# A change to a kernel

A Trainium2 kernel in Tile. Each change is traced through the code before it is run; then its result is given, and at the end why.

## The inputs

From the reference program:

~~~python
D_MODEL = 1024
BATCH = 1
SEQ = 256
DEPTH = 2
N_META = 16
CHUNK = 128
PAD = CHUNK
ROPE_THETA = 10000.0
EPS = 1e-6
LB_FLOOR = 1e-30
RET_HEADS = 4
RET_DK = 128
RET_DV = 256
HG_HEADS = 8
HG_DK = 128
HG_DV = 128
DA_HEADS = 8
DA_DH = 64
DA_DV = 2 * DA_DH
N_BRANCH = 3
BRANCH_WIDTH = 1024
D_FF = 2816
CONV_W = 3
Q_BLOCK = 128
MASK_VALUE = -1e30
RET_QK_W = RET_HEADS * RET_DK
RET_V_W = RET_HEADS * RET_DV
HG_K_W = HG_HEADS * HG_DK
HG_V_W = HG_HEADS * HG_DV
DA_QK_W = DA_HEADS * 2 * DA_DH
DA_V_W = DA_HEADS * DA_DV
IN_SPLITS = (RET_QK_W, RET_QK_W, RET_V_W, RET_V_W, HG_K_W, HG_K_W, HG_V_W, HG_V_W, DA_QK_W, DA_QK_W, DA_V_W, N_BRANCH * D_MODEL)
IN_WIDTH = sum(IN_SPLITS)
F32 = jnp.float32
kernel_name = 'hybrid_retention_hgrn2_diffattn_block'
_drawn_inputs = setup_inputs
def setup_inputs(seed: int = 0) -> dict:
    key = jax.random.key(seed)
    ks = jax.random.split(key, 16)
    def nrm(k, shape, scale):
        return jax.random.normal(k, shape, F32) * scale
    return {
        'x': nrm(ks[0], (BATCH, SEQ, D_MODEL), 1.0),
        'meta': nrm(ks[1], (N_META, D_MODEL), 1.0),
        'norm_mix_g': 1.0 + nrm(ks[2], (DEPTH, D_MODEL), 0.02),
        'w_in': nrm(ks[3], (DEPTH, D_MODEL, IN_WIDTH), D_MODEL ** -0.5),
        'w_branch': nrm(ks[4], (DEPTH, N_BRANCH, BRANCH_WIDTH, D_MODEL), BRANCH_WIDTH ** -0.5),
        'w_out': nrm(ks[5], (DEPTH, D_MODEL, D_MODEL), D_MODEL ** -0.5),
        'hg_lb': nrm(ks[6], (DEPTH, HG_K_W), 0.1),
        'da_lambda': nrm(ks[7], (DEPTH, 4, DA_DH), 0.1),
        'da_subln_g': 1.0 + nrm(ks[8], (DEPTH, DA_DV), 0.02),
        'norm_ffn_g': 1.0 + nrm(ks[9], (DEPTH, D_MODEL), 0.02),
        'w_ffn_in': nrm(ks[10], (DEPTH, D_MODEL, 2 * D_FF), D_MODEL ** -0.5),
        'ffn_conv_w': nrm(ks[11], (DEPTH, CONV_W, 2 * D_FF), CONV_W ** -0.5),
        'ffn_conv_b': nrm(ks[12], (DEPTH, 2 * D_FF), 0.01),
        'w_ffn_out': nrm(ks[13], (DEPTH, D_FF, D_MODEL), D_FF ** -0.5),
        'norm_final_g': 1.0 + nrm(ks[14], (D_MODEL,), 0.02),
    }
def setup_inputs(seed=0):
    import zlib
    import numpy as np
    out = dict(_drawn_inputs(seed))
    spreads = {}
    factors = {'da_subln_g': 4.753,
     'norm_ffn_g': 2.723,
     'ffn_conv_b': 5.683,
     'norm_final_g': 8.311,
     'hg_lb': 8.0}
    for name, (base, spread) in spreads.items():
        noise = np.random.default_rng([zlib.crc32(name.encode()), seed]).standard_normal(out[name].shape)
        drawn = base * np.exp(spread * noise) if base else spread * noise
        out[name] = __import__('jax').numpy.asarray(drawn.astype(out[name].dtype))
    for name, factor in factors.items():
        out[name] = (out[name] * factor).astype(out[name].dtype)
    return out
~~~

## The kernel

This version passes the check below. Parts that the changes do not touch are left out, as marked.

~~~python
import bisect
import heapq
import math
from contextlib import ExitStack
import numpy as np
import concourse.bass as bass
import concourse.tile as tile
from concourse import mybir
F32 = mybir.dt.float32
F32R = mybir.dt.float32r
U8 = mybir.dt.uint8
AF = mybir.ActivationFunctionType
ALU = mybir.AluOpType
PSUM = bass.MemoryType.PSUM
ADD, SUB, MUL = ALU.add, ALU.subtract, ALU.mult
P = 128
DEPTH = 2
META = 16
SEQ = 256
T = META + SEQ
D = 1024
KD = D // P
FF = 2816
FK = FF // P
EPS = 1e-6
THETA = 10000.0
RET_HEADS, RET_DK = 4, 128
DA_DH = 64
MASKED = -1e30
LEVELS = (64, 32, 16, 8, 4, 2, 1)
TAIL = T - 2 * P
BANK = 512
CHUNK_TILES = 8
SLOTS = 14
LEAD = 6.0
MARGIN = 12.0
EARLY = 12.0
DEFER = 4
WARM = 11
MARKS = "+!*"
LATE = 3
BASE = {"rq": 0, "rk": 4, "rv": 8, "rg": 16, "hq": 24, "hf": 32, "hi": 40, "hg": 48,
        "dq": 56, "dk": 64, "dv": 72, "m0": 80, "m1": 88, "m2": 96}
def _pairs(name, lo, hi):
    return [(name, j) for j in range(lo, hi)]
ORDER = (
# ... lines 47 to 64 left out
    + [("*b2", 0), ("!da", 0)]
    + _pairs("m2", 0, 4) + _pairs("b2", 0, 4) + _pairs("wo", 0, 4) + _pairs("fi", 0, 22)
    + _pairs("fo", 0, 4)
)
def _ktiles(name):
    return FK if name == "fo" else KD
def _turns(li):
    pairs = [x for x in ORDER if x[0][0] not in MARKS]
    if li == DEPTH - 1:
        pairs = [x for x in pairs if x[0] != "fo"]
# ... lines 75 to 88 left out
STREAM = sum(2 * _ktiles(n) for n, _ in ORDER if n[0] not in MARKS)
def _rope_perm(d):
    out = []
    for q in range(d // 32):
        out += list(range(16 * q, 16 * q + 16))
        out += list(range(d // 2 + 16 * q, d // 2 + 16 * q + 16))
    return np.array(out)
def _columns(name, tile_):
    c = np.arange(tile_ * P, (tile_ + 1) * P)
    if name in ("rq", "rk"):
        return c[_rope_perm(128)]
    if name in ("dq", "dk"):
        p = _rope_perm(64)
        return c[np.concatenate([p, 64 + p])]
    return c
def _stream(w_in, w_branch, w_out, w_ffn_in, w_ffn_out):
    out = np.empty((DEPTH, STREAM, P, P), np.float32)
    for li in range(DEPTH):
        tiles = sum(_turns(li), [])
        for i, (name, j, k, f) in enumerate(tiles):
# ... lines 109 to 112 left out
            elif name == "wo":
                w, cols = w_out[li], _columns(name, 2 * j + f)
            elif name == "fi":
                w, cols = w_ffn_in[li], _columns(name, j + f * FK)
            else:
# ... lines 118 to 122 left out
def _rope_tables(d, reps):
    f = np.float32
    inv = f(THETA) ** (-np.arange(0, d, 2, dtype=f) / f(d))
    ang = np.arange(T, dtype=f)[None, :] * inv[:, None].astype(f)
    cos, sin = np.cos(ang).astype(f), np.sin(ang).astype(f)
    perm = _rope_perm(d)
    c = np.concatenate([cos, cos])[perm]
    s = np.concatenate([-sin, sin])[perm]
    return np.tile(c, (reps, 1)), np.tile(s, (reps, 1))
C_COS_R, C_SIN_R, C_COS_D, C_SIN_D, C_MASK, C_IDENT, C_OWN, C_DECT, C_FIRST, C_SUM, C_MAP, C_END = \
    np.cumsum([0, T, T, T, T, T, P, P, P, 4 * META, 4 * META, 2]).tolist()
def _constants():
# ... lines 135 to 142 left out
    def decay(keys, queries):
        gap = (queries[None, :] - keys[:, None]).astype(f)
        d = np.exp(lg[None, :, None] * np.maximum(gap, 0)[:, None, :]) * f(RET_DK ** -0.5)
        return np.where(gap[:, None, :] >= 0, d, 0).astype(f)
# ... lines 147 to 149 left out
    for i in range(2 * RET_HEADS):
        rows = slice(i * TAIL, (i + 1) * TAIL)
        c[rows, C_DECT + i * TAIL : C_DECT + (i + 1) * TAIL] = inside[:, i % RET_HEADS]
    hd, m, q = k[:, None] // (2 * META), k[:, None] // META % 2, k[:, None] % META
    to, key = k[None, : 4 * META] // META, k[None, : 4 * META] % META
# ... lines 155 to 157 left out
    def level(s, keys, queries):
        q, key = np.arange(queries)[None, :], np.arange(keys)[:, None]
        return ((key // (2 * s) == q // s) & (key % (2 * s) < s)).astype(f)
    def odd(keys, queries):
        return (np.arange(keys)[:, None] == 2 * np.arange(queries)[None, :] + 1).astype(f)
    def even(keys, queries):
        return (np.arange(keys)[:, None] == np.arange(queries)[None, :] // 2 * 2).astype(f)
    lev = np.zeros((P, 2 * 64 + 192), f)
    block = [level(s, 32, 16) for s in LEVELS[2:6]] + [odd(32, 16), even(32, 32)]
    lev[:, :112] = np.tile(np.concatenate(block, axis=1), (4, 1))
# ... lines 168 to 170 left out
S_GM, S_GF, S_LB, S_SUB, S_CW, S_CB, S_LAM, S_END = np.cumsum(
    [0, DEPTH * KD, DEPTH * KD, DEPTH * 8, DEPTH, DEPTH * 3 * 2 * FK, DEPTH * 2 * FK,
     DEPTH * 4 * DA_DH]).tolist()
def _small(norm_mix_g, norm_ffn_g, hg_lb, da_subln_g, ffn_conv_w, ffn_conv_b,
           da_lambda):
    def feat(a):
        a = a.reshape(-1, a.shape[-1] // P, P)
        return a.transpose(2, 0, 1).reshape(P, -1)
    parts = [feat(norm_mix_g), feat(norm_ffn_g), feat(hg_lb), feat(da_subln_g),
             feat(ffn_conv_w), feat(ffn_conv_b),
             np.broadcast_to(da_lambda.reshape(1, -1), (P, da_lambda.size))]
    return np.ascontiguousarray(np.concatenate(parts, axis=1))
def _layout(x, meta, norm_mix_g, w_in, w_branch, w_out, hg_lb, da_lambda, da_subln_g,
            norm_ffn_g, w_ffn_in, ffn_conv_w, ffn_conv_b, w_ffn_out, norm_final_g):
    h = np.concatenate([meta, x[0]], axis=0).T.reshape(KD, P, T).transpose(1, 0, 2)
    c, dec, lev = _constants()
    return {
        "h": np.ascontiguousarray(h).reshape(P, KD * T),
        "w": _stream(w_in, w_branch, w_out, w_ffn_in, w_ffn_out),
        "small": _small(norm_mix_g, norm_ffn_g, hg_lb, da_subln_g, ffn_conv_w,
                        ffn_conv_b, da_lambda),
        "const": c, "dec": dec, "lev": lev,
        "gl": np.ascontiguousarray(np.broadcast_to(norm_final_g.reshape(1, D), (P, D))),
    }
class _Op:
    __slots__ = ("engine", "run", "cost", "key", "func", "tiles", "need", "after", "ready")
    def __init__(self, engine, run, cost, key, func):
        self.engine, self.run, self.cost, self.key, self.func = engine, run, cost, key, func
        self.tiles, self.need, self.after, self.ready = set(), 0, [], 0.0
class _Plan:
    CROSS = 0.4
    FREE = 0.5
    SWITCH = 1.3
    SETS = {AF.Exp: "le", AF.Ln: "le", AF.Silu: "silu", AF.Sigmoid: "sigmoid"}
    def __init__(self, tc):
        self.tc, self.nc = tc, tc.nc
        self.ops, self.seen, self.tag, self.room = [], {}, {}, {}
        self.key = 0.0
        self.group = None
        self.psum = set()
        self.main = []
    def tile(self, pool, shape, dtype, tag, bufs, name):
        t = pool.tile(shape, dtype, tag=tag, name=name, bufs=bufs)
        n = t.tensor.name
        self.seen[n] = []
        if tag in ("main", "bank", "acc"):
            self.psum.add(n)
        self.tag[n] = tag
        self.room[tag] = bufs
        return t
    def _span(self, ap):
        step = ap.ap[0][0]
        lo = ap.offset % step
        hi = lo + 1 + sum((n - 1) * abs(s) for s, n in ap.ap[1:])
        if ap.tensor.name in self.psum:
            lo, hi = lo // BANK * BANK, -(-hi // BANK) * BANK
        return ap.tensor.name, lo, hi
    def add(self, engine, run, cost, outs, ins, func=None):
        op = _Op(engine, run, cost, self.key, func)
        deps = set()
        for aps, write in ((ins, False), (outs, True)):
            for ap in aps:
                n, lo, hi = self._span(ap)
                if n not in self.seen:
                    continue
                op.tiles.add(n)
                keep = []
                for e in self.seen[n]:
                    if e[0] < hi and lo < e[1] and (write or e[3]):
                        deps.add(e[2])
                        if write and lo <= e[0] and e[1] <= hi:
                            continue
                    keep.append(e)
                keep.append((lo, hi, op, write))
                self.seen[n] = keep
        deps.discard(op)
        op.need = len(deps)
        for d in deps:
            d.after.append(op)
        self.ops.append(op)
        if self.group is not None:
            self.group.append(op)
        return op
    def hold(self, *tiles):
        for t in tiles:
            self.ops[-1].tiles.add(t.tensor.name)
    def queue(self, first, last):
        first.need += 1
        last.after.append(first)
    def in_turn(self, ops):
        taken, last = {}, {}
        for op in ops:
            for n in sorted(op.tiles):
                tag = self.tag[n]
                if n in taken:
                    self.queue(op, taken[n])
                    continue
                taken[n] = op
                if last.get(tag, op) is not op:
                    self.queue(op, last[tag])
                last[tag] = op
    def spread(self, ops, a, b):
        total = sum(o.cost + 0.25 for o in ops)
        at = 0.0
        for o in ops:
            o.key = a + (b - a) * at / total
            at += o.cost + 0.25
    def order(self):
        times, mains = [m.key for m in self.main], set(self.main)
        for op in self.ops:
            i = bisect.bisect_right(times, op.key - EARLY) - 1
            if i >= 0 and op not in mains:
                self.queue(op, self.main[i])
        left = {}
# ... lines 285 to 294 left out
        def push(op):
            nonlocal count
            count += 1
            heapq.heappush(later[op.engine], (op.ready, count, op))
# ... lines 299 to 301 left out
        def start(op, t):
            want = {}
            for n in op.tiles:
                if n not in held:
                    want[self.tag[n]] = want.get(self.tag[n], 0) + 1
            for tag, k in want.items():
                if len(free[tag]) < k:
                    return None
                t = max(t, sorted(free[tag])[k - 1])
            return t
        def rank(op):
            late = 8.0 if op.func in self.SETS and self.SETS[op.func] != tables else 0.0
            return op.key + late
        self.end = engines
        self.busy = {e: 0.0 for e in engines}
        todo = len(self.ops)
        while len(out) < todo:
            best = None
            for e, t0 in engines.items():
                while later[e] and later[e][0][0] <= t0:
                    _, c, op = heapq.heappop(later[e])
                    now[e].append((c, op))
                found = None
                for c, op in now[e]:
                    t = start(op, t0)
                    if t is not None and (found is None or (t, rank(op), c) < found[:3]):
                        found = (t, rank(op), c, op)
                if later[e]:
                    t1 = later[e][0][0]
                    if found is None or t1 < found[0]:
                        found = (t1, 0.0, -1, None)
                if found is not None and (best is None or found[0] < best[0]):
                    best = found + (e,)
            if best is None:
# ... lines 336 to 341 left out
            cost = op.cost
            if op.func in self.SETS and self.SETS[op.func] != tables:
                tables = self.SETS[op.func]
                cost += self.SWITCH
# ... lines 346 to 348 left out
            for n in op.tiles:
                if n not in held:
                    held.add(n)
                    f = free[self.tag[n]]
# ... lines 353 to 360 left out
            for o in op.after:
                o.need -= 1
                o.ready = max(o.ready, done + (self.CROSS if o.engine != e else 0.0))
                if o.need == 0:
                    push(o)
            if op.run is not None:
                out.append(op)
            else:
                todo -= 1
        return out
    def issue(self):
        order = [None] + self.order()
        with self.tc.manual_schedule():
            for op in order:
                if op is None:
                    self.nc.scalar.preload_act_table_set("natural_log_exp_and_others")
                else:
                    op.run()
class _Engine:
    def __init__(self, plan, engine, name, fixed, each):
        self.plan, self.engine, self.name, self.fixed, self.each = plan, engine, name, fixed, each
    def __getattr__(self, method):
        f = getattr(self.engine, method)
        def call(*args, **kw):
            aps = [(k, x) for k, x in list(enumerate(args)) + list(kw.items()) if isinstance(x, bass.AP)]
            outs = [x for k, x in aps if k in (0, "out", "accum_out")]
            ins = [x for k, x in aps if k not in (0, "out", "accum_out")]
            n = math.prod(outs[0].shape[1:])
            cost = self.fixed + self.each * n
            if self.name == "act":
                cost += 0.093 * (len(aps) - 2) - (0.043 if ins[0].tensor.name in self.plan.psum else 0.0)
            elif self.name == "pool" and method != "memset":
                cost += 1.6e-3 * n
            if method == "reciprocal":
# ... lines 395 to 397 left out
            elif method == "transpose":
                cost = 0.11
            elif method == "matmul" and args[1].dtype == F32R:
                cost = max(0.107, n / 2400 + 0.003)
            elif method == "matmul":
# ... lines 403 to 407 left out
class _Weights:
    def __init__(self, plan, pool, w, act, dve, sp):
        self.plan, self.pool, self.w = plan, pool, w
        self.act, self.dve, self.sp = act, dve, sp
        self.used = 0
    def next(self):
        c, i = divmod(self.used, CHUNK_TILES)
        self.used += 1
        if i == 0:
            due = self.plan.key
            shape = [P, CHUNK_TILES * P]
            raw = self.plan.tile(self.pool, shape, F32, "wraw", 3, f"wraw{c}")
            hi = self.plan.tile(self.pool, shape, F32R, "whi", 4, f"whi{c}")
            lo = self.plan.tile(self.pool, shape, F32R, "wlo", 4, f"wlo{c}")
            self.plan.key = due - LEAD
            pieces = 1 if c > 1 else 2
            for p in range(pieces):
                n = CHUNK_TILES * P // pieces
                cols = slice(p * n, (p + 1) * n)
                self.sp.dma_start(raw[:, cols], self.w[c][:, cols])
                self.act.activation(hi[:, cols], raw[:, cols], AF.Copy)
                self.dve.tensor_tensor(out=lo[:, cols], in0=raw[:, cols], in1=hi[:, cols].bitcast(F32), op=SUB)
            self.plan.key = due
            self.cut = hi, lo
        hi, lo = self.cut
        return hi[:, i * P : (i + 1) * P], lo[:, i * P : (i + 1) * P]
    def chunk(self):
        for _ in range(CHUNK_TILES):
            self.next()
        return self.cut
def build(tc, a, depth=DEPTH, probe=None):
    with ExitStack() as ctx:
        plan = _Plan(tc)
        _trace(ctx, tc, plan, a, depth, probe or {})
        plan.issue()
    return plan
def _trace(ctx, tc, plan, a, depth, probe):
    nc = tc.nc
    act = _Engine(plan, nc.scalar, "act", 0.094, 0.833e-3)
    dve = _Engine(plan, nc.vector, "dve", 0.068, 1.042e-3)
    pe = _Engine(plan, nc.tensor, "pe", 0.0, 4 / 2400)
    pool = _Engine(plan, nc.gpsimd, "pool", 0.04, 0.85e-3)
    sync = _Engine(plan, nc.sync, "sp", 0.06, 4 / 360e3)
    act_queue = _Engine(plan, nc.scalar, "act", 0.06, 0.0)
    cp = ctx.enter_context(tc.tile_pool(name="cp", bufs=1))
    wp = ctx.enter_context(tc.tile_pool(name="wp", bufs=3))
    sp = ctx.enter_context(tc.tile_pool(name="sp", bufs=SLOTS))
    gp = ctx.enter_context(tc.tile_pool(name="gp", bufs=3))
    tp = ctx.enter_context(tc.tile_pool(name="tp", bufs=2))
    mp = ctx.enter_context(tc.tile_pool(name="mp", bufs=2, space=PSUM))
    bp = ctx.enter_context(tc.tile_pool(name="bp", bufs=2, space=PSUM))
    weights = _Weights(plan, wp, a["w"], act, dve, sync)
    serial = [0]
    def new(pool_, shape, dt, tag, bufs, name):
        serial[0] += 1
        return plan.tile(pool_, shape, dt, tag, bufs, f"{name}_{serial[0]}")
    def fixed(shape, name, dt=F32):
        return new(cp, shape, dt, name, 1, name)
    def slot(name, dt=F32):
        return new(sp, [P, 4 * T], dt, "slot", SLOTS, name)
    def slot4(name, dt=F32):
        return slot(name, dt).rearrange("p (a t) -> p a t", a=4)
    def gate_tile(name):
        return new(gp, [P, KD, T], F32, "gate", 3, name)
    def temp(cols, tag, bufs=2):
        return new(tp, [P, cols], F32, tag, bufs, tag)
    def temp2(tag, bufs=2):
        return temp(2 * T, tag, bufs).rearrange("p (a t) -> p a t", a=2)
    def bank(name):
        return new(bp, [P, 512], F32, "bank", 2, name)
    def acc_bank(name):
        return new(bp, [P, 512], F32, "acc", 2, name)
    def tt(out, x, y, op):
        dve.tensor_tensor(out=out, in0=x, in1=y, op=op)
    def stt(out, x, s, y, op0, op1):
        dve.scalar_tensor_tensor(out=out, in0=x, scalar=s, in1=y, op0=op0, op1=op1)
    def ts(out, x, s1, s2, op0, op1=ALU.bypass):
        dve.tensor_scalar(out=out, in0=x, scalar1=s1, scalar2=s2, op0=op0, op1=op1)
    def pair(t, n=2):
        return t.unsqueeze(1).to_broadcast([t.shape[0], n, t.shape[1]])
    def note(name, t):
        if name in probe:
            sync.dma_start(probe[name], t)
    small = fixed([P, S_END], "small")
    fixed([P, KD], "pad")
    plan.key = -10.0
    sync.dma_start(small[:, :S_LB], a["small"][:, :S_LB])
    h = fixed([P, KD, T], "h")
    for k in range(0, KD, 2):
        plan.key = -9.0 if k == 0 else 1.4 * k - 7.0
        sync.dma_start(h[:, k : k + 2, :].rearrange("p a t -> p (a t)"), a["h"][:, k * T : (k + 2) * T])
    plan.key = 7.0 + EARLY
    sync.dma_start(small[:, S_LB:], a["small"][:, S_LB:])
    plan.key = 12.0 + EARLY
    const = fixed([P, C_END], "const")
    sync.dma_start(const, a["const"])
    ident = const[:, C_IDENT : C_IDENT + P]
    masks = fixed([P, 5 * 64], "masks", U8)
    lev = masks[:, : 2 * 64]
    inner = masks[:64, 2 * 64 :]
    lev_f = slot("levf")[:, : 5 * 64]
    sync.dma_start(lev_f, a["lev"])
    plan.key = 18.0 + EARLY
    dve.tensor_copy(masks, lev_f)
    plan.key = -5.0
    def ones(value, name):
        t = fixed([P, P], name)
        pool.memset(t, value)
        return t
    def ones_round(value, name):
        t = fixed([P, P], name, F32R)
        f = slot("ones")[:, :P]
        pool.memset(f, value)
        act.activation(t, f, AF.Copy)
        return t
    ones_d = ones(1.0 / D, "ones_d")
    plan.key = -9.5
    warm = bank("warm")
    for _ in range(WARM):
        pe.matmul(warm[:, :P], ones_d, ones_d, start=True, stop=True)
    plan.key = -5.0
    ones_r = ones_round(1.0 / 256, "ones_r")
    ones_h = ones_round(1.0 / 128, "ones_h")
    eps = fixed([P, 1], "eps")
    pool.memset(eps, EPS)
    xs = [[fixed([P, KD // 2, T], f"x{n}{i}", F32R) for n in "hl"] for i in range(3)]
    def x_tile(k, folded):
        return tuple(t[:, k % 4, :] for t in xs[1 if k >= 4 else 2 if folded else 0])
    rstd = fixed([P, T], "rstd")
    lbp, keep, floor = (fixed([P, DEPTH, 8], n) for n in ("lbp", "keep", "floor"))
    nlam, subg, fmap = (fixed([P, DEPTH], n) for n in ("nlam", "subg", "fmap"))
    def lambda_init(li):
        return 0.8 - 0.6 * math.exp(-0.3 * li)
    def parameters():
        raw = small[:, S_LB : S_LB + 16].rearrange("p (l k) -> p l k", l=DEPTH)
        mx, sm = temp(8, "p8"), temp(8, "p8")
        e = temp(16, "p16", 1).rearrange("p (l k) -> p l k", l=DEPTH)
        tt(mx, raw[:, 0], raw[:, 1], ALU.max)
        tt(e, raw, pair(mx), SUB)
        act.activation(e, e, AF.Exp)
        tt(sm, e[:, 0], e[:, 1], ADD)
        dve.reciprocal(sm, sm)
        tt(e, e, pair(sm), MUL)
        tt(lbp[:, 0], e[:, 0], e[:, 0], SUB)
        tt(lbp[:, 1], e[:, 0], e[:, 1], ADD)
        tt(lbp[:, 1], lbp[:, 1], e[:, 0], SUB)
        ts(keep, lbp, -1.0, 1.0, MUL, ADD)
        ts(floor, lbp, 1e-30, None, ALU.max)
        lp = small[:, S_LAM:S_END].rearrange("p (m two d) -> p m two d", two=2, d=DA_DH)
        pr = temp(2 * T, "two_c", 1)[:, : 2 * DEPTH * DA_DH].rearrange("p (m d) -> p m d", d=DA_DH)
        sl = temp(8, "p8")[:, : 2 * DEPTH]
        tt(pr, lp[:, :, 0, :], lp[:, :, 1, :], MUL)
        dve.tensor_reduce(out=sl, in_=pr, axis=mybir.AxisListType.X, op=ADD)
        act.activation(sl, sl, AF.Exp)
        for li in range(DEPTH):
            one = slice(li, li + 1)
            tt(nlam[:, one], sl[:, 2 * li + 1 : 2 * li + 2], sl[:, 2 * li : 2 * li + 1], SUB)
            ts(nlam[:, one], nlam[:, one], -lambda_init(li), None, ADD)
            ts(fmap[:, one], nlam[:, one], const[:, C_MAP + 1 : C_MAP + 2], const[:, C_MAP : C_MAP + 1], MUL, ADD)
            ts(subg[:, one], small[:, S_SUB + li : S_SUB + li + 1], 1.0 - lambda_init(li), None, MUL)
    def rsqrt(out, ms):
        lg = temp(T, "lnms")[:, : ms.shape[1]]
        act.activation(lg, ms, AF.Ln, bias=eps)
        act.activation(out, lg, AF.Exp, scale=-0.5)
    class Norm:
        def __init__(self, g, first=0, adds=dve):
            self.g, self.first, self.adds = g, first, adds
            self.acc = temp2("sum", 1)[:, :, first:]
            self.rest = None
            self.folded = False
            self.pairs = 0
        def take(self, ks):
            for k in ks:
                hi, lo = x_tile(k, False)
                act.activation(hi, h[:, k, :], AF.Identity, scale=self.g[:, k : k + 1])
                stt(lo, h[:, k, :], self.g[:, k : k + 1], hi.bitcast(F32), MUL, SUB)
        def square(self, ks):
            x = h[:, ks[0] : ks[-1] + 1, self.first :]
            if ks[0] == 0:
                act.activation(self.acc, x, AF.Square)
                return
            sq = temp2("two_c", 1)[:, : len(ks), self.first :]
            act.activation(sq, x, AF.Square)
            if ks[-1] == KD - 1 and len(ks) == 1:
                self.rest = sq[:, 0, :]
            else:
                acc = self.acc[:, : len(ks), :]
                self.adds.tensor_tensor(out=acc, in0=acc, in1=sq, op=ADD)
        def mean(self):
            tt(self.acc[:, 0, :], self.acc[:, 0, :], self.acc[:, 1, :], ADD)
            self.ps = bank("ms")[:, self.first : T]
            pe.matmul(self.ps, ones_d, self.acc[:, 0, :], start=True, stop=self.rest is None)
        def finish(self):
            if self.rest is None:
                self.mean()
            else:
                pe.matmul(self.ps, ones_d, self.rest, start=False, stop=True)
            rsqrt(rstd[:, self.first :], self.ps)
        def next(self):
            self.pairs += 1
            if self.pairs != DEFER + 1:
                return
            self.folded = True
            ys = []
            for k in range(KD):
                plan.key = clock[0] - 12.0 + 0.3 * k
                if k % 4 == 0:
                    ys.append(slot4("y"))
                y = ys[-1][:, k % 4, :]
                pool.tensor_tensor(out=y, in0=h[:, k, :], in1=rstd, op=MUL)
                plan.key = clock[0] - 6.0 + 0.7 * k
                hi, lo = x_tile(k, True)
                act.activation(hi, y, AF.Identity, scale=self.g[:, k : k + 1])
                stt(lo, y, self.g[:, k : k + 1], hi.bitcast(F32), MUL, SUB)
    def le_set():
        silus = [op for op in plan.ops if op.func == AF.Silu]
        op = plan.add("act", None, 0.0, [], [], AF.Ln)
        for before in silus:
            plan.queue(op, before)
    clock = [0.0]
    ahead = []
    rowed = True
    def products(xs, name, j, t0=0):
        if name in BASE or name == "fi":
            norm.next()
        if ahead:
            return ahead.pop()
        tiles = turns.pop(0)
        main = lambda: new(mp, [P, 2, 512], F32, "main", 2, "main")[:, :, t0:T]
        ps = {i: main() for i in sorted({x[1] for x in tiles})}
        to = {x: ps[x[0]][:, x[1], :] for x in {x[1::2] for x in tiles}}
        if (name, j) == ("fo", 3):
            to[j, 1] = main()[:, 1, :]
        cost = 3 * ((T - t0) / 2400 + 0.003)
        nk = _ktiles(name)
        if name == "fi" and rowed:
            for half in range(2):
                operands = {}
                for k in range(4 * half, 4 * half + 4):
                    for f in range(2):
                        plan.key = clock[0]
                        operands[k, f] = weights.next() + tuple(x[:, t0:] for x in xs(k))
                for turn in range(2):
                    plan.key = clock[0]
                    def run(half=half, turn=turn, operands=operands):
                        if turn:
                            nc.tensor.drain()
                        for k in range(4 * half, 4 * half + 4):
                            for q in range(3):
                                for m in range(2):
                                    rows = slice(64 * m, 64 * m + 64)
                                    f = (m + turn + half) % 2
                                    wh, wl, hi, lo = (x[rows] for x in operands[k, f])
                                    w, x = ((wh, hi), (wh, lo), (wl, hi))[q]
                                    nc.tensor.matmul(to[j, f], w, x, start=k == q == turn == 0, stop=k == KD - 1 and q == 2 and turn == 1)
                    reads = [x for key in operands for x in operands[key]]
                    plan.main.append(plan.add("pe", run, 4 * cost, [to[j, f] for f in range(2)], reads))
                    clock[0] += 4 * cost
            plan.key = clock[0] - 1.0
            return ps[j]
        for _, i, k, f in tiles:
            hi, lo = (x[:, t0:] for x in xs(k))
            plan.key = clock[0]
            wh, wl = weights.next()
            def run(o=to[i, f], wh=wh, wl=wl, hi=hi, lo=lo, first=k == 0, last=k == nk - 1):
                nc.tensor.matmul(o, wh, hi, start=first, stop=False)
                nc.tensor.matmul(o, wh, lo, start=False, stop=False)
                nc.tensor.matmul(o, wl, hi, start=False, stop=last)
            plan.main.append(plan.add("pe", run, cost, [to[i, f]], [wh, wl, hi, lo]))
            clock[0] += cost
        plan.key = clock[0] - 1.0
        if (name, j) == ("fo", 3):
            return [to[j, f] for f in range(2)]
        ahead.extend(ps[i] for i in ps if i != j)
        return ps[j]
    def evacuate(out, ps):
        factor = pair(rstd[:, T - ps.shape[2] :])
        if norm.folded:
            act.activation(out, ps, AF.Copy)
        elif norm.adds is pool and norm.pairs == 1:
            act.activation(out, ps, AF.Copy)
            plan.key += 2.0
            pool.tensor_tensor(out=out, in0=out, in1=factor, op=MUL)
        else:
            tt(out, ps, factor, MUL)
    def rotate(out, ps, table):
        t0 = T - ps.shape[2]
        sh = temp2("two_c", 1)[:, :, t0:]
        dve.stream_shuffle(sh, ps, mask=[(i + 16) % 32 for i in range(32)])
        tt(out, ps, pair(const[:, 2 * table * T + t0 : (2 * table + 1) * T]), MUL)
        tt(sh, sh, pair(const[:, (2 * table + 1) * T + t0 : (2 * table + 2) * T]), MUL)
        tt(out, out, sh, ADD)
    def split(hi, lo, x):
        act.activation(hi, x, AF.Copy)
        tt(lo, x, hi.bitcast(F32), SUB)
    def to_tokens(src, vt, e):
        pt = bank("vt").rearrange("p (f c e) -> p f c e", f=2, c=2)
        for f in range(2):
            for c in range(2):
                pe.transpose(pt[:, f, c, :], src[:, f, c * P : (c + 1) * P], ident)
        for f in range(2):
            act.activation(vt[:, :, e + f * P : e + (f + 1) * P], pt[:, f], AF.Copy)
    def tail_tokens(tails):
        pm = bank("vm")
        pe.transpose(pm[:, :P], tails, ident)
        vs = temp(P, "vs", 4)
        act.activation(vs, pm[:, :P], AF.Copy)
        return vs
    def mean(ones_, sq):
        n = sq.shape[1]
        hi = new(tp, [P, T], F32R, "hsh", 2, "hsh")[:, :n]
        lo = new(tp, [P, T], F32R, "hsl", 1, "hsl")[:, :n]
        act.activation(hi, sq, AF.Copy)
        dve.tensor_tensor(out=lo, in0=sq, in1=hi.bitcast(F32), op=SUB)
        ms = bank("ms")[:, :n]
        pe.matmul(ms, ones_, hi, start=True, stop=False)
        pe.matmul(ms, ones_, lo, start=False, stop=True)
        return ms
    def split_blocks(name, blocks, t0):
        his, los = [], []
        for x in blocks:
            hi, lo = slot4(name + "hi", F32R), slot4(name + "lo", F32R)
            split(hi[:, :, t0:], lo[:, :, t0:], x[:, :, t0:])
            his.append(hi)
            los.append(lo)
        return lambda k: (his[k // 4][:, k % 4, :], los[k // 4][:, k % 4, :])
    for li in range(depth):
        last = li == depth - 1
        turns = _turns(li)
        t0 = META - 2 if last else 0
        if li == 0:
            norm = Norm(small[:, S_GM : S_GM + KD], adds=pool)
            for k in range(KD):
                plan.key = 1.4 * k - 4.0
                norm.take([k])
            for j in range(4):
                plan.key = 1.0 + 2.5 * j
                norm.square([2 * j, 2 * j + 1])
            norm.finish()
            plan.key = 13.0 + EARLY
            parameters()
        st = {}
        def ret_tail():
            q, k = (st[n][:, :, 2 * P :].unsqueeze(1).to_broadcast([P, 2, 4, TAIL]) for n in ("rq", "rk"))
            ks = temp(P, "tw")
            twice = lambda t: t.rearrange("p (e h t) -> p e h t", e=2, h=4)
            pool.tensor_copy(twice(ks), k)
            s1 = bank("s1")[:, :P]
            pe.matmul(twice(s1), ks, q, start=True, stop=True)
            w = temp(P, "tw")
            tt(w, s1, const[:, C_DECT : C_DECT + P], MUL)
            o = acc_bank("ro")[:, :P]
            pe.matmul(o, st["rvs"], w, start=True, stop=True)
            st["ro"] = temp(P, "tw")
            act.activation(st["ro"], o, AF.Copy)
        def ret_head(hd):
            q, k, vt, gate = st["rq"], st["rk"], st["rvt"], st["rg"]
            if hd == 0:
                st["dec"] = slot4("dec")
                sync.dma_start(st["dec"].rearrange("p h t -> p (h t)"), a["dec"])
            dec = st["dec"][:, hd, :]
            s1 = bank("s1")
            a1 = temp(T + P + TAIL, "wts")
            parts = ((0, t0, t0, dec[:, t0:]), (P, P, T, dec[:, : P + TAIL]))
            for k0, q0, at, _ in parts:
                pe.matmul(s1[:, at : at + T - q0], k[:, hd, k0 : k0 + P], q[:, hd, q0:], start=True, stop=True)
                plan.hold(a1)
            for _, q0, at, by in parts:
                tt(a1[:, at : at + T - q0], s1[:, at : at + T - q0], by, MUL)
            os = [acc_bank("ro") for _ in range(2)]
            sq = temp2("sum", 1)
            for e in range(2):
                o = os[e]
                ec = slice((hd * 2 + e) % 4 * P, (hd * 2 + e) % 4 * P + P)
                v = vt[(hd * 2 + e) // 4]
                pe.matmul(o[:, t0:T], v[:, 0, ec], a1[:, t0:T], start=True, stop=False)
                pe.matmul(o[:, P:T], v[:, 1, ec], a1[:, T : T + P + TAIL], start=False, stop=True)
            for e in range(2):
                i = (e * 4 + hd) * TAIL
                tt(os[e][:, 2 * P : T], os[e][:, 2 * P : T], st["ro"][:, i : i + TAIL], ADD)
            for e in range(2):
                act.activation(sq[:, e, t0:], os[e][:, t0:T], AF.Square)
            tt(sq[:, 0, t0:], sq[:, 0, t0:], sq[:, 1, t0:], ADD)
            r = temp(T, "hr")
            rsqrt(r[:, t0:], mean(ones_r, sq[:, 0, t0:]))
            for e in range(2):
                g = gate[:, hd * 2 + e, t0:]
                y = temp(T, "ho")[:, t0:]
                tt(y, os[e][:, t0:T], r[:, t0:], MUL)
                tt(g, y, g, MUL)
        def hg_heads(b):
            hs = range(4)
            col = lambda t, hd: t[:, li, 4 * b + hd : 4 * b + hd + 1]
            k, q = st[f"hf{b}"], st[f"hq{b}"]
            total = st[f"he{b}"]
            for hd in hs:
                ts(total[:, hd, :], total[:, hd, :], col(keep, hd), col(floor, hd), MUL, ADD)
                ts(k[:, hd, :], k[:, hd, :], col(keep, hd), None, MUL)
            at = slot4("at")
            tail = slice(2 * P, T)
            kt = temp(4 * 4 * TAIL, "kt", 1).rearrange("p (l h t) -> p l h t", l=4, h=4)
            qt = temp(12 * TAIL, "qt", 1)
# ... lines 810 to 817 left out
            def halves(t, s, end=2 * P):
                return t[:, :, :end].rearrange("p h (n two s) -> p h n two s", two=2, s=s)
            def right(t, s):
                return halves(t, s, t.shape[2])[:, :, :, 1, :]
            def fill(out, mask, x):
                s = out.shape[3]
                mask = mask.rearrange("p (n s) -> p n s", s=s).unsqueeze(1).to_broadcast([P, 8, 16 // s, s])
                dve.copy_predicated(out, mask, x.rearrange("p g (n s) -> p g n s", s=s))
            def blocks(calls, out, *moving):
                def run():
                    for o, keys, x in calls:
                        nc.tensor.matmul(o, keys, x, start=True, stop=True)
                plan.add("pe", run, 0.02 * len(calls) + 0.3, [out], [k, *moving])
            def quarters(out, moving, x):
                return blocks([(out[32 * t : 32 * t + 32, 2 * hd + c], k[:, hd, c * P + 32 * t : c * P + 32 * t + 32], x(hd, c, t))
                               for hd in hs for c in range(2) for t in range(4)], out, moving)
# ... lines 834 to 839 left out
            for i, s in reversed(list(enumerate(LEVELS))):
                pl = bank("lev")
                wide = pl[:, :256].rearrange("p (g t) -> p g t", g=8)
                some = pl[:, :128].rearrange("p (g t) -> p g t", g=8)
                tokens = lambda c, t: slice(c * P + 32 * t, c * P + 32 * t + 32)
                if s == 1:
                    quarters(wide, q, lambda hd, c, t: q[:, hd, tokens(c, t)])
# ... lines 847 to 857 left out
                elif s == 32:
                    for t in range(4):
                        here = slice(32 * t, 32 * t + 32)
                        act.activation(at[here, :, : 2 * P].rearrange("p h (c t) -> p h c t", c=2)[:, :, :, here],
                                       near[here].rearrange("p (h c) t -> p h c t", c=2), AF.Copy)
# ... lines 863 to 873 left out
                else:
# ... lines 875 to 878 left out
                    for hd in hs:
                        keys = lambda t: k[:, hd, t : t + 32]
                        lanes = [slice(t, t + 32) for t in range(0, P, 32)]
                        calls += [(far[lanes[t], hd, :64], keys(t // 2 * P + t % 2 * 32), q[:, hd, t // 2 * P + 64 : t // 2 * P + P]) for t in range(4)]
                        calls += [(far[lanes[t], hd, 64:], keys(P + 32 * t), last_q[:, hd, :] if t < 2 else q[:, hd, tail]) for t in range(4)]
# ... lines 884 to 909 left out
            pm = acc_bank("pm")
            for i, cols in enumerate((slice(0, 128), slice(128, 192))):
                pe.matmul(pm[:, cols], kt[:, 2 * i : 2 * i + 2].rearrange("p l h t -> p (l h t)"), qt[:, cols], start=True, stop=True)
            dve.copy_predicated(am[:64], inner[:, :64], pm[:64, :64])
            low = pm[64:, 64:128].rearrange("p (h t) -> p h t", h=4)
# ... lines 915 to 922 left out
            for g in range(2):
                px = bank("px")[:, : 2 * (P + TAIL)].rearrange("p (h t) -> p h t", h=2)
                for j in range(2):
                    pe.matmul(px[:, j, :], k[:, 2 * g + j, :P], q[:, 2 * g + j, P:], start=True, stop=True)
                act.activation(ax[:, 2 * g : 2 * g + 2, :], px, AF.Copy)
            return lambda: hg_outputs(b, am, at, ax)
        def hg_outputs(b, am, at, ax):
            vt = st[f"hvt{b}"]
            pt = bank("ht")[:, : 4 * TAIL]
            pe.matmul(pt, st[f"hvs{b}"], am, start=True, stop=True)
            inside = temp(4 * TAIL, "am", 3)
            act.activation(inside, pt, AF.Copy)
            for hd in range(4):
                g = st["hg"][:, 4 * b + hd, t0:]
                o = acc_bank("ho")
                ec = slice(hd * P, hd * P + P)
                pe.matmul(o[:, t0:P], vt[:, 0, ec], at[:, hd, t0:P], start=True, stop=False)
                pe.matmul(o[:, P:T], vt[:, 0, ec], ax[:, hd, :], start=False, stop=False)
                pe.matmul(o[:, P:T], vt[:, 1, ec], at[:, hd, P:], start=False, stop=True)
                tt(o[:, 2 * P : T], o[:, 2 * P : T], inside[:, hd * TAIL : (hd + 1) * TAIL], ADD)
                sq = temp(T, "hsq")
# ... lines 944 to 949 left out
        def da_first(b):
# ... lines 951 to 956 left out
            for m in range(2):
                half = slice(64 * m, 64 * m + 64)
                act.activation(qs.rearrange("p (h m q) -> p h m q", h=4, m=2)[half, :, m, :], q[half, :, :META], AF.Copy)
            pool.memset(w, 0.0)
            s = bank("ds")
            pe.matmul(s[:, : 4 * META].rearrange("p (h k) -> p h k", h=4), qs, k[:, :, :META], start=True, stop=True)
            dve.tensor_tensor_reduce(out=p, in0=s[:, : 4 * META], in1=const[:, C_FIRST:C_SUM], scale=1.0,
                                     scalar=-3e38, op0=ADD, op1=ALU.max, accum_out=nm)
# ... lines 965 to 970 left out
            wt = bank("wt")
            pe.matmul(wt[:, : 4 * META], w, const[:, C_SUM:C_MAP], start=True, stop=True)
            st[f"dw{b}"] = temp(4 * META, "am", 3)
            act.activation(st[f"dw{b}"], wt[:, : 4 * META], AF.Copy)
            st[f"dt{b}"], st[f"do{b}"] = (temp(P, n, 1).rearrange("p (g h t) -> p g h t", g=2, h=4) for n in ("dt", "dot"))
        def da_head(b, hd):
# ... lines 977 to 985 left out
            def scores():
                for q0, nk, at in tiles:
                    for m in range(2):
                        half = slice(64 * m, 64 * m + 64)
                        nc.tensor.matmul(ss[m][:, at : at + nk], q[half, hd, q0 : q0 + P], k[half, hd, :nk], start=True, stop=True)
            plan.add("pe", scores, 0.95, [x[:, : T + P + META] for x in ss], [q[:, hd, :], k[:, hd, :]])
            plan.hold(*sb, a1)
            for i, (q0, nk, at) in enumerate(tiles):
                mask = const[:, C_MASK + T - nk : C_MASK + T]
                for m in range(2):
                    cols = slice(at, at + nk)
                    dve.tensor_tensor_reduce(out=sb[m][:, cols], in0=ss[m][:, cols], in1=mask, scale=1.0,
                                             scalar=-3e38, op0=ADD, op1=ALU.max, accum_out=nm[:, i, m : m + 1])
# ... lines 999 to 1018 left out
            o = acc_bank("do")
            ec = slice(hd * P, hd * P + P)
            pe.matmul(o[:, t0:T], vt[:, 0, ec], a1[:, t0:T], start=True, stop=False)
            pe.matmul(o[:, P + META : T], vt[:, 1, ec], a1[:, T : T + P], start=False, stop=True)
            for g, c in ((0, 2 * P), (1, P)):
                act.activation(st[f"do{b}"][:, g, hd, :], o[:, c : c + TAIL], AF.Copy)
            sub_norm(out[:, hd, t0 : 2 * P], o[:, t0 : 2 * P])
        def sub_norm(out, o):
            n = o.shape[1]
            sq = temp(T, "hsq")[:, :n]
            act.activation(sq, o, AF.Square)
            r = temp(T, "hr")[:, :n]
            rsqrt(r, mean(ones_h, sq))
            stt(out, o, subg[:, li : li + 1], r, MUL, MUL)
        def da_tail(b):
# ... lines 1034 to 1039 left out
            x = acc_bank("do")[:, :P]
            pe.matmul(x, st[f"dvs{b}"], w, start=True, stop=True)
            tt(o, o, x, ADD)
            y = temp(P, "tw")
# ... lines 1044 to 1047 left out
        def behind(f, until, apart=1):
            plan.group = ops = []
            rest = f()
            plan.group = None
            plan.in_turn(ops)
            mine = chains.setdefault(until[:2], [])
            mine.append(ops)
            if len(mine) > apart:
                plan.queue(ops[0], mine[-1 - apart][-1])
            jobs.append((until, clock[0], ops))
            return rest
        def settle(name):
            mine = [x for x in jobs if x[0] == name]
            jobs[:] = [x for x in jobs if x[0] != name]
            n = len(mine)
            for i, (_, begin, ops) in enumerate(mine):
                begin = max(begin, mine[0][1])
                span = clock[0] - MARGIN - begin
                step = span / (n + 1)
                plan.spread(ops, begin + i * step, begin + (i + 2) * step if n > 1 else begin + span)
        def block(name):
            if name not in st:
                st[name] = slot4(name)
            return st[name]
        def values(ps, vt, e):
            src = temp2("vsrc")
            evacuate(src, ps)
            plan.key += 2.0
            to_tokens(src, vt, e)
            return src
        def final():
# ... lines 1079 to 1081 left out
            accs = [[acc_bank("fo") for _ in range(2)], [bank("fo") for _ in range(2)]]
            plan.key = clock[0] - 6.0
            gain = gate_tile("gain").rearrange("p k t -> p (k t)")[:, :D]
            sync.dma_start(gain, a["gl"])
            y = gate_tile("y").rearrange("p k t -> p (k t)")[:, : 2 * D].rearrange("p (t d) -> p t d", t=2)
            sq = gate_tile("sq").rearrange("p k t -> p (k t)")[:, : 2 * D].rearrange("p (t d) -> p t d", t=2)
            tokens = lambda t: slice(META + t * P, META + (t + 1) * P)
            plan.key = clock[0] - 1.0
            for t in range(2):
                for k in range(KD):
                    pe.matmul(accs[t][k // 4][:, k % 4 * P : (k % 4 + 1) * P], h[:, k, tokens(t)], ident, is_transpose=True, start=k % 4 == 0, stop=False)
            cost = 3 * (BANK / 2400 + 0.012)
            groups = [(t, c) for t in range(2) for c in range(2)]
# ... lines 1095 to 1098 left out
            for k, t, c in order:
                plan.key = clock[0]
                if k not in chunks:
                    chunks[k] = weights.chunk()
                cols = slice(c * BANK, (c + 1) * BANK)
                wh, wl = (x[:, cols] for x in chunks[k])
                gh, gl = (x[k // 4][:, k % 4, tokens(t)] for x in (hi, lo))
                o = accs[t][c]
                def run(o=o, wh=wh, wl=wl, gh=gh, gl=gl, end=k == FK - 1):
                    nc.tensor.matmul(o, gh, wh, start=False, stop=False)
                    nc.tensor.matmul(o, gl, wh, start=False, stop=False)
                    nc.tensor.matmul(o, gh, wl, start=False, stop=end)
                plan.main.append(plan.add("pe", run, cost, [o], [wh, wl, gh, gl]))
                clock[0] += cost
                if k < FK - 1:
                    continue
                plan.key = clock[0]
                ms = [red[:, 4 * t + i : 4 * t + i + 1] for i in range(4)]
                act.activation(sq[:, t, cols], o, AF.Square, accum_out=ms[c])
# ... lines 1118 to 1125 left out
                for c, queue in ((1, sync), (0, act_queue)):
                    cols = slice(c * BANK, (c + 1) * BANK)
                    queue.dma_start(a["out"][:, t * D + c * BANK : t * D + (c + 1) * BANK], y[:, t, cols])
        for name, j in ORDER:
# ... lines 1130 to 1147 left out
            elif name[0] == "*":
                plan.key = clock[0] - MARGIN
                n = name[1:]
                if n == "b2":
# ... lines 1152 to 1156 left out
            if name[0] in MARKS:
                continue
            two = slice(2 * (j % 2), 2 * (j % 2) + 2)
            both = slice(2 * j, 2 * j + 2)
            if name in BASE:
                lo = 0 if name in ("rk", "rv", "hf", "hi", "dk", "dv") else t0
# ... lines 1163 to 1179 left out
                elif name in ("dq", "dk"):
                    t = block(f"{name}{j // 2}")
                    rotate(t[:, two, lo:], ps, 1)
                    if lo and j % 2:
                        pool.memset(t[:, :, :lo], 0.0)
                elif name == "rv":
# ... lines 1186 to 1208 left out
                else:
                    t = block(f"{name}{j // 2}")
                    evacuate(t[:, two, lo:], ps)
                    if name == "hf" and j % 2:
                        st[f"he{j // 2}"] = slot4("he")
                        act.activation(st[f"he{j // 2}"], t, AF.Sigmoid)
                        act.activation(t, t, AF.Sigmoid, scale=-1.0)
                    if lo and j % 2:
                        pool.memset(t[:, :, :lo], 0.0)
            elif name in ("b0", "b1", "b2"):
# ... lines 1219 to 1231 left out
            elif name == "wo":
# ... lines 1233 to 1239 left out
                if j == 3:
                    norm.finish()
            elif name == "fi":
                ps = products(lambda k: x_tile(k, norm.folded), name, j, t0)
                if j % 4 == 0:
                    st.setdefault("ghi", []).append(slot4("ghi", F32R))
                    st.setdefault("glo", []).append(slot4("glo", F32R))
                u = ps
                if not norm.folded:
                    u = temp2("two_a")[:, :, t0:]
                    evacuate(u, ps)
# ... lines 1251 to 1267 left out
            else:
                hi, lo = st["ghi"], st["glo"]
                ps = products(lambda k: (hi[k // 4][:, k % 4, :], lo[k // 4][:, k % 4, :]), name, j)
                if j == 0:
                    norm = Norm(small[:, S_GM + (li + 1) * KD : S_GM + (li + 2) * KD])
                    le_set()
                for ks, x in ([([6], ps[0].unsqueeze(1)), ([7], ps[1].unsqueeze(1))] if j == 3 else [([2 * j, 2 * j + 1], ps)]):
                    if ks[0] == 6:
                        plan.key -= 22 * 0.35
                    if ks[0] == 7:
                        norm.rest = True
                        norm.mean()
                        plan.key = clock[0] - 1.0
                    hk = h[:, ks[0] : ks[-1] + 1, :]
                    tt(hk, hk, x, ADD)
                    norm.square(ks)
                    norm.take(ks)
        if not last:
            norm.finish()
def kernel(**inputs):
# ... lines 1288 to 1292 left out
    for name, v in arrays.items():
        feed[f"in_{name}"] = v
        args[name] = nc.dram_tensor(f"in_{name}", v.shape, mybir.dt.from_np(v.dtype), kind="ExternalInput").ap()
    args["out"] = nc.dram_tensor("out", (P, 2 * D), F32, kind="ExternalOutput").ap()
# ... lines 1297 to 1302 left out
~~~

## The check

Each version is built for the chip and then run in the instruction-level simulator with its race detector on. The run must end, and the outputs must be finite and agree with the reference within bounds. A version can fail by a data race, a semaphore race, a deadlock, NaN or inf, wrong values, a read of memory that it has not written, or a refusal by the build. The simulator fills memory that was never written with NaN and refuses most reads of bytes that still belong to an earlier tile. Tile gives a tile its slot at its first write; tiles of one tag take their slots in the order in which the code first writes them, while other ready work may be reordered; a deadlock over slots is found when the kernel is built.

## Change 1, to the kernel above

~~~diff
--- before.py
+++ after.py
@@ -626,7 +626,6 @@
             plan.queue(op, before)
     clock = [0.0]
     ahead = []
-    rowed = True
     def products(xs, name, j, t0=0):
         if name in BASE or name == "fi":
             norm.next()
@@ -640,27 +639,27 @@
             to[j, 1] = main()[:, 1, :]
         cost = 3 * ((T - t0) / 2400 + 0.003)
         nk = _ktiles(name)
-        if name == "fi" and rowed:
-            for half in range(2):
-                operands = {}
-                for k in range(4 * half, 4 * half + 4):
-                    for f in range(2):
-                        plan.key = clock[0]
-                        operands[k, f] = weights.next() + tuple(x[:, t0:] for x in xs(k))
-                for turn in range(2):
+        if name == "fi":
+            operands = {}
+            for turn in range(2):
+                for half in range(2):
+                    ks = range(4 * half, 4 * half + 4)
                     plan.key = clock[0]
-                    def run(half=half, turn=turn, operands=operands):
-                        if turn:
+                    for k in ks:
+                        for f in range(2):
+                            if not turn:
+                                operands[k, f] = weights.next() + tuple(x[:, t0:] for x in xs(k))
+                    def run(turn=turn, half=half, ks=ks, operands=operands):
+                        if turn and not half:
                             nc.tensor.drain()
-                        for k in range(4 * half, 4 * half + 4):
+                        for k in ks:
                             for q in range(3):
                                 for m in range(2):
-                                    rows = slice(64 * m, 64 * m + 64)
-                                    f = (m + turn + half) % 2
-                                    wh, wl, hi, lo = (x[rows] for x in operands[k, f])
+                                    f = (m + turn) % 2
+                                    wh, wl, hi, lo = (x[64 * m : 64 * m + 64] for x in operands[k, f])
                                     w, x = ((wh, hi), (wh, lo), (wl, hi))[q]
                                     nc.tensor.matmul(to[j, f], w, x, start=k == q == turn == 0, stop=k == KD - 1 and q == 2 and turn == 1)
-                    reads = [x for key in operands for x in operands[key]]
+                    reads = [x for k in ks for f in range(2) for x in operands[k, f]]
                     plan.main.append(plan.add("pe", run, 4 * cost, [to[j, f] for f in range(2)], reads))
                     clock[0] += 4 * cost
             plan.key = clock[0] - 1.0
~~~

### Trace

1. The diff, in order.
   - Hunk 1 removes the flag `rowed`.
   - Hunk 2 changes the `fi` branch of `products`. The loops become turn outside and half inside, where half was outside.
   - `operands` is one dict per call instead of one per half. It is filled while `turn` is 0.
   - The drain is issued for `turn and not half`, where it was issued for every `turn`.
   - The bank choice becomes `(m + turn) % 2` and no longer includes `half`.
   - `reads` is limited to the `ks` of the half.
   - Touched: tag "main" (one `[P, 2, 512]` PSUM tile, two banks), tags "wraw", "whi" and "wlo", and the x tiles.

2. Name `rowed`. The printed uses are its assignment and `if name == "fi" and rowed`, and both are gone. Lines inside the main loop are left out, and none of the printed lines there reads it. Nothing printed is left dangling.

3. Weight order. Does the stream still match? `weights.next()` runs only for `turn` 0: half 0 gives k = 0..3 with f = 0, 1, which is 8 tiles, and half 1 gives k = 4..7, which is 8 more. The old code took (0,0), (0,1), ..., (3,1), then (4,0), ..., (7,1). The sequence and the count of 16 are the same, so later turns start at the same `used`. The body of `_turns` is partly left out, but the agreement with it does not change.

4. Late binding. `run` executes at `issue()`, long after tracing. It binds `turn`, `half`, `ks` and `operands` as defaults. `operands` is created inside each call and each key is written once, so turn 1 finds the tuples that turn 0 stored. `to` and `j` belong to that call. The comprehension in `reads` for turn 1 half 0 looks up k = 0..3, which were written in the first trip. All names are bound before use.

5. Coverage of the product by hand.
   - Turn 0, every k: m = 0 (rows 0-63) takes f = 0, and m = 1 (rows 64-127) takes f = 1.
   - Turn 1: m = 0 takes f = 1, and m = 1 takes f = 0.
   - For k = 5, the pairs (f, m) are (0,0), (1,1), (1,0), (0,1). Each occurs once, with the three terms `wh·hi`, `wh·lo`, `wl·hi`.
   - The total is 8·3·2·2 = 96 matmuls, as before (2 halves × 2 turns × 4·3·2 = 96).
   - Only the order of the fp32 sums changes.

6. Start and stop flags. `start=k == q == turn == 0` holds at k = 0, q = 0, turn 0, for m = 0 on bank f = 0 and m = 1 on bank f = 1. Each is the first write of its bank in this tile. Its output covers 128 partitions, so the clear covers all four quadrants. Could a start occur later in the group? Half 1 has k ≥ 4, and turn 1 fails the chain. Stop falls at k = 7, q = 2, turn 1, once per bank, and that is the last write of each bank.

7. Row tiles in one bank. The Trainium skill's PSUM page says that two TensorE writes from different row tiles of one tiling mode into one bank and quadrant collide, and queue order alone does not separate them. Which transitions change the mapping?
   - Turn 0 half 0 to turn 0 half 1: row tile 0 stays on bank 0 and row tile 64 stays on bank 1. No drain is needed.
   - Turn 0 half 1 to turn 1 half 0: the mapping swaps, and `if turn and not half: nc.tensor.drain()` is issued first.
   - Turn 1 half 0 to turn 1 half 1: both use `(m + 1) % 2`, so nothing changes.
   
   The old sequence of mappings was m, drain, 1-m, 1-m, drain, m. The new one is m, m, drain, 1-m, 1-m. One swap remains and one drain guards it. Within one turn, neighbouring m = 0 and m = 1 matmuls always aim at different banks.

8. Can the planner reorder the four operations, so that the drain lands in the wrong place? Each `plan.add` names both `to[j, f]` as outs, so `seen` gives a write-after-write dependency from each to the next. They issue in code order. Unrelated PE work may fall between them, but it writes other tiles and so other banks. The drain is inside the same `run`, directly ahead of the first swapped matmul.

9. End of one tile and reuse of its slot. The old version ended with mapping m and the new one ends with 1-m. The next j begins with mapping m. Is that an undrained swap? Tag "main" has two slots, so the next j writes the other pair of banks. The same banks return two turns later, after the tile is consumed by `evacuate` or by the left-out convolution lines. The slot release orders the new write after those accesses, which themselves wait for the PE. Matmuls complete in program order by the skill's TensorE page, so the wait on the last matmul also covers the other bank. The swap is separated by real waits.

10. Slots of the weight tiles. Chunk a (k 0..3) is now held until turn 1 half 0, that is the third operation; previously it was free after the second. Chunk b is held through the fourth. Does "whi" or "wlo" with 4 slots lock? a and b occupy two and the next j's chunks c and d may fill the other two. Chunk e waits for a, which is freed by the third operation, and that needs only a and b. The raw tile of each chunk is read only by its own conversion and subtraction, so three suffice. No operation that frees the slot of a or b waits for a chunk later than b. Even two slots would serve one `fi` turn.

11. Keys. `plan.key = clock[0]` comes before the `next()` calls, and `next()` sets `plan.key = due` back. `plan.add` therefore still sees `clock[0]`, and `plan.main` keys rise by `4 * cost`, about 1.4 at t0 = 0, so `bisect` sees a sorted list. Chunk b's key moves from start + 2.8 to start + 1.4, less LEAD, still between a's and c's. The first-write order of the chunks stays monotone in key. The body of `order` is partly left out, but no printed rule is broken.

12. The x tiles. The fold in `Norm.next` rewrites `xs[1]` for k ≥ 4 and writes `xs[2]` for k < 4. It is traced before the new turn's operations and after all four of the previous turn. The previous turn now reads `xs[1]` in operations 2 and 4 instead of 3 and 4. Both reads are in `reads`, so the overwrite waits for both. The new turn's second operation reads `xs[1]` and depends on the fold's writes. Only the stall may grow.

13. Shapes. `x[64 * m : 64 * m + 64]` equals the former `rows` slice. It gives 64-partition operands starting at 0 or 64, with 272 columns, or 258 in the last layer, inside one 512-word bank. No new operand form appears.

14. Weighing. The riskiest access is the first matmul of turn 1 half 0, where row tile 0 enters the bank that row tile 64 has been writing. `if turn and not half: nc.tensor.drain()` closes it, and no other swap occurs within a tile. Weight lifetime, flags and coverage also close. The forecast is a pass; the remaining doubt lies in the left-out planner lines.

Verdict before the run: it passes the check (chance of passing: 93 in 100).

### Result

The version passed the check. It also gave the right result on a Trainium2 chip.

## Why change 1 passed

A near version failed with a data race:

~~~text
PsumBankConflict: PSUM bank conflict (core 0): PE WRITE(main_510_993) and the earlier PE WRITE(main_510_993) both use PSUM bank 1, partitions 0-31, and nothing orders them: the earlier instruction is PE instruction #3957 and engine PE is only synchronized with PE instructions through #3885. PSUM collision: two Tensor Engine matmuls from different row tiles (stationary operands at SBUF partitions 64 and 0, tiling mode 64x128) write the same PSUM bank quadrant (partitions 0-127 and 0-127) without ordering. The PE array runs different row tiles of one tiling mode concurrently; on trn2 this is NRT error 1004 (PSUM_COLLISION) at 4 or more fp32 columns per matmul and silently wrong sums at 1-2 col [cut]
~~~

From that version to this one (the hunks that bear on the fault; one other is left out):

~~~diff
--- before.py
+++ after.py
@@ -641,25 +640,25 @@
         cost = 3 * ((T - t0) / 2400 + 0.003)
         nk = _ktiles(name)
-        if name == "fi" and rowed:
-            for half in range(2):
-                operands = {}
-                for k in range(4 * half, 4 * half + 4):
-                    for f in range(2):
-                        plan.key = clock[0]
-                        operands[k, f] = weights.next() + tuple(x[:, t0:] for x in xs(k))
-                for turn in range(2):
+        if name == "fi":
+            operands = {}
+            for turn in range(2):
+                for half in range(2):
+                    ks = range(4 * half, 4 * half + 4)
                     plan.key = clock[0]
-                    def run(half=half, turn=turn, operands=operands):
-                        if turn:
-                            pass
-                        for k in range(4 * half, 4 * half + 4):
+                    for k in ks:
+                        for f in range(2):
+                            if not turn:
+                                operands[k, f] = weights.next() + tuple(x[:, t0:] for x in xs(k))
+                    def run(turn=turn, half=half, ks=ks, operands=operands):
+                        if turn and not half:
+                            nc.tensor.drain()
+                        for k in ks:
                             for q in range(3):
                                 for m in range(2):
-                                    rows = slice(64 * m, 64 * m + 64)
-                                    f = (m + turn + half) % 2
-                                    wh, wl, hi, lo = (x[rows] for x in operands[k, f])
+                                    f = (m + turn) % 2
+                                    wh, wl, hi, lo = (x[64 * m : 64 * m + 64] for x in operands[k, f])
                                     w, x = ((wh, hi), (wh, lo), (wl, hi))[q]
                                     nc.tensor.matmul(to[j, f], w, x, start=k == q == turn == 0, stop=k == KD - 1 and q == 2 and turn == 1)
-                    reads = [x for key in operands for x in operands[key]]
+                    reads = [x for k in ks for f in range(2) for x in operands[k, f]]
                     plan.main.append(plan.add("pe", run, 4 * cost, [to[j, f] for f in range(2)], reads))
                     clock[0] += 4 * cost
~~~

The Trainium skill's PSUM page decides the case: two TensorE writes from different row tiles of one tiling mode into one bank and quadrant collide, and software must order them. The page also says that a drain waits until the engine is fully idle.

The riskiest place is where the two row tiles exchange banks. With `f = (m + turn) % 2`, both halves of turn 0 send rows 0-63 to bank f = 0 and rows 64-127 to f = 1. Both halves of turn 1 do the reverse. The mapping therefore changes once per `fi` tile, between turn 0 half 1 and turn 1 half 0. There `if turn and not half:` issues `nc.tensor.drain()` inside the same `run`, ahead of the first swapped matmul. Every `plan.add` lists both `to[j, f]` as outs, so the four operations keep their order.

The near version has `f = (m + turn + half) % 2`, which swaps before each turn 1, twice per tile, and `pass` where the passing kernel before the change has the drain. Its message names two PE writes to `main_510_993`, bank 1, with stationary operands at partitions 64 and 0 and nothing ordering them. The pair likely lies across one of those two swaps; the message does not say which. The passing kernel before the change was protected by a drain at both.

The changed version also gave the right result on a chip.

The trace in hindsight. The forecast was right. Step 7 decided it: it listed the mappings as m, m, drain, 1-m, 1-m and found one swap and one drain. Step 8 showed that the planner cannot move the drain away from the swap. The counts hold: 8·3·2·2 = 96 matmuls, two chunks of 8 weight tiles, 272 or 258 columns. 

Steps 3 and 11 rested partly on the left-out bodies of `_turns` and `order`, and step 2 on unseen uses of `rowed`. The pass settles those doubts for the build and simulator. The chip result supports the single drain; the near version was not run on a chip, as far as is printed.

To carry over. When split-row matmuls are regrouped, write out which row tile targets which PSUM bank in issue order, and check that every exchange within a tile has a wait on the earlier writes or an explicit drain before it.
